# A change to a kernel

A Trainium2 kernel in raw Bass. Each change is traced through the code before it is run; then its result is given, and at the end why.

## The inputs

From the reference program:

~~~python
D_MODEL = 2048
BATCH = 1
SEQ = 256
DEPTH = 1
PLE_DIM = 256
D_FF = 5632
EPS = 1e-6
MLA_HEADS = 8
QK_NOPE = 128
QK_ROPE = 64
QK_HEAD = QK_NOPE + QK_ROPE
V_HEAD = 128
Q_LORA = 512
KV_LORA = 256
ROPE_BASE = 10000.0
Q_BLOCK = 128
MLA_OUT = MLA_HEADS * V_HEAD
MLA_IN = Q_LORA + KV_LORA + QK_ROPE
RWKV_HEAD = 64
RWKV_HEADS = 16
RWKV_DIM = RWKV_HEADS * RWKV_HEAD
DECAY_LORA = 64
AAA_LORA = 64
GATE_LORA = 128
GN_EPS = 64e-5
RWKV_IN = 3 * RWKV_DIM + DECAY_LORA + AAA_LORA + GATE_LORA
D_MIX = MLA_OUT + RWKV_DIM
D_IN = MLA_IN + RWKV_IN
kernel_name = "hymba_mla_rwkv7_macaron_ple"
~~~

The reference program's inputs, by name, type and shape:

~~~text
x: float32 [1, 256, 2048]
p: float32 [1, 1, 256, 256]
norm_ffn1: float32 [1, 2048]
w1_gate: float32 [1, 2048, 5632]
w1_up: float32 [1, 2048, 5632]
w1_down: float32 [1, 5632, 2048]
norm_mix: float32 [1, 2048]
w_in: float32 [1, 2048, 4160]
q_a_norm: float32 [1, 512]
w_q_b: float32 [1, 512, 1536]
kv_a_norm: float32 [1, 256]
w_kv_b: float32 [1, 256, 2048]
q_norm: float32 [1, 192]
k_norm: float32 [1, 192]
mu_shift: float32 [1, 3328]
w0: float32 [1, 1024]
w_w2: float32 [1, 64, 1024]
a0: float32 [1, 1024]
w_a2: float32 [1, 64, 1024]
w_g2: float32 [1, 128, 1024]
k_k: float32 [1, 1024]
k_a: float32 [1, 1024]
r_k: float32 [1, 16, 64]
ln_x_w: float32 [1, 1024]
ln_x_b: float32 [1, 1024]
w_out: float32 [1, 2048, 2048]
norm_ffn2: float32 [1, 2048]
w2_gate: float32 [1, 2048, 5632]
w2_up: float32 [1, 2048, 5632]
w2_down: float32 [1, 5632, 2048]
norm_ple: float32 [1, 2048]
w_ple_gate: float32 [1, 2048, 2048]
w_ple_proj: float32 [1, 256, 2048]
~~~

## The kernel

This version passes the check below. Parts that the changes do not touch are left out, as marked.

~~~python
from collections import namedtuple
from contextlib import ExitStack
import numpy as np
import concourse.bass as bass
from concourse import mybir
F32 = mybir.dt.float32
F32R = mybir.dt.float32r
U32 = mybir.dt.uint32
ALU = mybir.AluOpType
ACT = mybir.ActivationFunctionType
X_AXIS = mybir.AxisListType.X
P = 128
SEQ, D, FF, PLE = 256, 2048, 5632, 256
TT = SEQ // P
KD = D // P
HEADS, NOPE, ROPE, VH = 8, 128, 64, 128
# ... lines 17 to 20 left out
RH, RN = 16, 64
# ... lines 22 to 26 left out
CHUNK = 64
NCHUNK = SEQ // CHUNK
COLS = 512
BLK = 2048
NFF = FF // COLS
FKT = COLS // P
RAW, WHI, WLO = 3, 3, 2
# ... lines 34 to 36 left out
WIN_CHUNKS = [(0, Q_LORA), (Q_LORA, KV_LORA + ROPE), (MLA_IN + 3 * RD, LORA)] + \
             [(MLA_IN + COLS * j, COLS) for j in (0, 2, 4, 1, 3, 5)]
NEARLY = 3
QB = WIN + 4 * NEARLY
KVB = QB + HEADS * QK // COLS
WIN2 = KVB + 2
# ... lines 43 to 48 stand in the diff
def win_block(ci):
    return WIN + 4 * ci if ci < NEARLY else WIN2 + 4 * (ci - NEARLY)
def block_width(n):
# ... lines 52 to 90 left out
def hybrid_layer(nc, table, w, out):
    where = constant_table()[1]
    ctx = ExitStack()
    with ctx:
# ... lines 95 to 110 left out
        whi = sb("whi", [P, WHI, BLK], F32R)
        wlo = sb("wlo", [P, WLO, BLK], F32R)
        x = sb("x_resid", [P, TT, D])
        xT_hi = sb("xT_hi", [P, KD, SEQ], F32R)
        xT_lo = sb("xT_lo", [P, KD, SEQ], F32R)
        HT = base[0]
        hT_hi = sb("hT_hi", [P, FKT, SEQ], F32R)
        hT_lo = sb("hT_lo", [P, FKT, SEQ], F32R)
# ... lines 119 to 173 left out
        vv = sb("vv", [P, TT, 256])
# ... lines 175 to 180 left out
        X = sb("X", [P, 8, CHUNK], at=HT)
# ... lines 182 to 185 left out
        AB = sb("AB", [P, 8, 2 * CHUNK])
        AK = sb("AK", [P, 8, 2 * CHUNK])
        Y = sb("Y", [P, 8, RN])
        W1T = sb("W1T", [P, 2, TT, P])
        U = sb("U", [P, TT, 256])
        S = sb("S", [P, 2, RN])
        SP = sb("SP", [P, 2, RN])
        oo = sb("oo", [P, TT, 256])
        tmp = sb("tmp", [P, TT, 256])
        og = sb("og", [P, TT, 256])
# ... lines 196 to 223 left out
        PS = ctx.enter_context(nc.psum_tensor("PS", [P, 8, COLS], F32))
        ident = const("ident")
# ... lines 226 to 232 left out
        hi_ready, lo_ready, block_used = map(sem, ("hi_ready", "lo_ready", "block_used"))
# ... lines 234 to 250 left out
        PT_ready, attended, ho_ready, head_hi, heads_out = map(sem, ("PT_ready", "attended", "ho_ready", "head_hi", "heads_out"))
# ... lines 252 to 255 left out
        norm_used, front_ready, v_handed, turned, AR_a, AR_v = map(
# ... lines 257 to 259 left out
        ab_done, ak_done, ab_ready, ak_ready = map(sem, ("ab_done", "ak_done", "ab_ready", "ak_ready"))
        xinit, inv_q, inv_qs, inv_x = map(sem, ("xinit", "inv_q", "inv_qs", "inv_x"))
        low_ready, up_ready = sem("low_ready"), sem("up_ready")
        y_done, y_ready, w1_done, w1_ready, w2_done, w2_ready = map(
            sem, ("y_done", "y_ready", "w1_done", "w1_ready", "w2_done", "w2_ready"))
        ws_done, u_ready, rs_done, rs_copied, ds_done, s_ready, ou_done, ou_read = map(
            sem, ("ws_done", "u_ready", "rs_done", "rs_copied", "ds_done", "s_ready", "ou_done", "ou_read"))
        o_ready, o_turned = sem("o_ready"), sem("o_turned")
        proj_evac, p_loaded, p_turned, p_hi, p_ready, gate_ready, y_added, stored, first_tile_done = map(
            sem, ("proj_evac", "p_loaded", "p_turned", "p_hi", "p_ready", "gate_ready", "y_added", "stored", "first_tile_done"))
        block = ctx.enter_context(nc.Block())
        def f32(t):
            return t.bitcast(F32)
        READ_FFN1, READ_OUT, READ_FFN2 = 2, 2 + 4 * NFF, 6 + 4 * NFF
        def load_block(sp, n, src, it=0):
            kt, c = src.shape[1], src.shape[2]
            if n >= RAW:
                sp.wait_ge(lo_ready, n - RAW + 1 + 12 * it)
            sp.dma_start(raw[:, n % RAW, 0:kt * c].rearrange("p (k c) -> p k c", k=kt), src).then_inc(
                raw_loaded[n % RAW], 16)
        def split_hi(act, n, it=0):
            if n >= BLOCKS:
                return
            wd = block_width(n)
            act.wait_ge(raw_loaded[n % RAW], 16 * (n // RAW + 1) + 64 * it)
            if n >= WHI:
                act.wait_ge(block_used, n - WHI + 1 + 12 * it)
            nc.scalar.activation(whi[:, n % WHI, 0:wd], raw[:, n % RAW, 0:wd], ACT.Copy).then_inc(hi_ready, 1)
        def split_lo(dve, n, it=0):
            if n >= BLOCKS:
                return
            wd = block_width(n)
            dve.wait_ge(hi_ready, n + 1 + 12 * it)
            if n >= WLO:
                dve.wait_ge(block_used, n - WLO + 1 + 12 * it)
            nc.vector.tensor_tensor(wlo[:, n % WLO, 0:wd], raw[:, n % RAW, 0:wd], f32(whi[:, n % WHI, 0:wd]),
                                    ALU.subtract).then_inc(lo_ready, 1)
        def products(pe, n, hi, lo, kts, banks, cols, first, last, it=0):
            pe.wait_ge(lo_ready, n + 1 + 12 * it)
            wd = cols * len(banks)
            for j, kt in enumerate(kts):
                for t in range(TT):
                    for g in range(len(banks)):
                        acc = PS[:, banks[g][t], 0:cols]
                        c = slice(j * wd + g * cols, j * wd + (g + 1) * cols)
                        st, en = first and j == 0, last and j == len(kts) - 1
                        a, b = hi[:, kt, t * P:(t + 1) * P], lo[:, kt, t * P:(t + 1) * P]
                        nc.tensor.matmul(acc, a, whi[:, n % WHI, c], start=st, stop=False)
                        nc.tensor.matmul(acc, a, wlo[:, n % WLO, c], start=False, stop=False)
                        ins = nc.tensor.matmul(acc, b, whi[:, n % WHI, c], start=False, stop=en)
            ins.then_inc(block_used, 1)
# ... lines 311 to 325 left out
        def xT_parts_hi(act, k, units):
            for u in units:
                act.wait_ge(xT_turned, 8 * k + u + 1)
                for j in range(2):
                    kt = 2 * u + j
                    ins = nc.scalar.activation(xT_hi[:, kt, :], PS[:, turn_bank(k, u), j * SEQ:(j + 1) * SEQ], ACT.Copy,
                                               scale=gains[:, 16 * k + kt:16 * k + kt + 1])
                ins.then_inc(xT_hi_ready, 1)
        def xT_parts_lo(dve, k, units):
            for u in units:
                dve.wait_ge(xT_hi_ready, 8 * k + u + 1)
                for j in range(2):
                    kt = 2 * u + j
# ... lines 339 to 347 left out
        def h_turn(pe, f, i, it=0, b=6):
# ... lines 349 to 356 left out
        def down(pe, f, n, i, it=0, last=False, turn_next=False):
# ... lines 358 to 368 left out
        def first_products(pe):
            for j in range(FKT):
                pe.wait_ge(first_lo_ready if j < FKT // 2 else lo_ready, 1)
# ... lines 372 to 377 left out
            ins.then_inc(block_used, 1)
        def pe_columns(pe, f, n, i, it=0, turn_next=False):
# ... lines 380 to 386 left out
        def pe_ffn(pe, f, B):
# ... lines 388 to 396 left out
            if f == 0:
# ... lines 398 to 400 left out
                nc.tensor.transpose(PS[:, 7, 0:70], gain_rows[:, :], ident[0:70, 0:70]).then_inc(gains_turned, 1)
# ... lines 402 to 407 left out
        def silu(act, f, B, it=0):
            act.wait_ge(block_used, B + 4 + 12 * it)
# ... lines 410 to 412 left out
        def hT_part_hi(act, f, i, it=0, dst=None, b=6):
            act.wait_ge(h_turned, NFF * f + i + 1 + it)
            nc.scalar.activation((dst or hT_hi)[:, :, :].rearrange("p (b j) s -> p b (j s)", b=2), PS[:, b:b + 2, :],
                                 ACT.Copy).then_inc(hT_hi_ready, 1)
        def act_start(act):
            nc.scalar.activation(gate_step[:, 2:3], gains[:, 0:1], ACT.Copy).then_inc(table_loaded, 1)
            xT_parts_hi(act, 0, (0, 1))
            act.wait_ge(raw_loaded[0], 16)
            for c, done in ((slice(0, BLK // 2), first_hi_ready), (slice(BLK // 2, BLK), hi_ready)):
                nc.scalar.activation(whi[:, 0, c], raw[:, 0, c], ACT.Copy).then_inc(done, 1)
# ... lines 423 to 457 left out
        def hidden(dve, f, n, i, it=0):
            dve.wait_ge(silu_ready, NFF * f + i + 1 + it)
            dve.wait_ge(block_used, n + 12 * it)
# ... lines 461 to 464 left out
        def hT_part_lo(dve, f, i, it=0, dst=None, hi=None, b=6):
            dve.wait_ge(hT_hi_ready, NFF * f + i + 1 + it)
# ... lines 467 to 475 stand in the diff
            ins.then_inc(banks_read, 1)
        def dve_start(dve):
            xT_parts_lo(dve, 0, (0, 1))
            for c, begun, done in ((slice(0, BLK // 2), first_hi_ready, first_lo_ready), (slice(BLK // 2, BLK), hi_ready, lo_ready)):
                dve.wait_ge(begun, 1)
                nc.vector.tensor_tensor(wlo[:, 0, c], raw[:, 0, c], f32(whi[:, 0, c]), ALU.subtract).then_inc(done, 1)
# ... lines 482 to 484 left out
        def dve_columns(dve, f, n, i, it=0):
# ... lines 486 to 529 left out
        CHUNK_BANKS = [(4, 5), (6, 7)]
# ... lines 531 to 612 left out
        def z_out(act, ci):
            act.wait_ge(block_used, win_block(ci) + 4)
            cols = WIN_CHUNKS[ci][1]
# ... lines 616 to 622 left out
        def act_w_in(act):
            xT_parts_hi(act, 1, (4, 5))
            def lat_hi_parts(kts):
                for kt in kts:
                    dst = hT_hi[:, kt, :] if kt < 4 else kvT_hi[:, kt - 4, :]
                    ins = nc.scalar.activation(dst, PS[:, kt // 2, (kt % 2) * SEQ:(kt % 2 + 1) * SEQ], ACT.Copy,
                                               scale=gains[:, 64 + kt:65 + kt])
# ... lines 630 to 655 left out
            for j in range(3):
                act.wait_ge(block_used, QB + j + 1)
# ... lines 658 to 662 left out
            for half in range(2):
                act.wait_ge(block_used, KVB + half + 1)
                for g in range(2):
                    for t in range(TT):
                        c = (2 * half + g) * COLS
                        ins = nc.scalar.activation(kv[:, t, c:c + COLS], PS[:, 4 * half + 2 * g + t, :], ACT.Copy,
                                                   scale=rstd[:, 10 + t:11 + t])
# ... lines 670 to 718 left out
        def factor(dve, col, n, per_dim):
# ... lines 720 to 732 left out
        def dve_w_in(dve, front, with_decay):
            xT_parts_lo(dve, 1, (4, 5))
            def lat_lo_parts(kts):
                dve.wait_ge(lat_hi, 1 + kts[0] // 4)
                for kt in kts:
                    hi, lo = (hT_hi, hT_lo) if kt < 4 else (kvT_hi, kvT_lo)
# ... lines 739 to 882 left out
        def act_exps(act, it):
            for i, sc in enumerate((sc0, sc1)):
                act.wait_ge(neg_max, 2 * it + i + 1)
                for hh in range(4):
                    ins = nc.scalar.activation(sc[:, hh, :], sc[:, hh, :], ACT.Exp, bias=mx[:, i, hh:hh + 1],
                                               scale=ssq[:, 0, i, 4 * it + hh:4 * it + hh + 1], accum_out=den[:, i, hh:hh + 1])
# ... lines 889 to 919 left out
        def dve_q(dve):
            dve.wait_ge(q_squares, 2 * HEADS)
            nc.vector.tensor_scalar(ssq[:, 0, :, :], ssq[:, 0, :, :], 1.0 / QK, EPS, ALU.mult, ALU.add).then_inc(qk_var, 1)
# ... lines 923 to 940 left out
        GROUPS = RH // 4
# ... lines 942 to 960 left out
        def pool_aux(pool):
# ... lines 962 to 984 left out
            pool.wait_ge(block_used, QB + 3)
# ... lines 986 to 1004 left out
        def pool_rwkv(pool):
# ... lines 1006 to 1013 left out
            def finish(r):
                pool.wait_ge(out_centred, r + 1)
                if r:
                    pool.wait_ge(heads_out, 2 + r)
                g.tensor_tensor(og[:, :, :], oo[:, :, :], bc_t(lnc[:, 0, :]), ALU.mult).then_inc(norm_used, 1)
# ... lines 1019 to 1027 left out
                g.tensor_tensor(og[:, :, :], og[:, :, :], out_gate(r), ALU.mult).then_inc(o_ready, 1)
# ... lines 1029 to 1043 left out
        def gate_loads(engine, r):
            gc, wl3 = GC[r % 2], WL[r % 2]
            cols = bass.ds(256 * r, 256)
            for k, (m, b) in enumerate((("w_w2", "w0"), ("w_a2", "a0"))):
                engine.dma_start(wl3[0:64, k, :], w[m][:, cols]).then_inc(loaded(r)[0], 16)
                engine.dma_start(wl3[64:65, k, :], w[b][cols].unsqueeze(0)).then_inc(loaded(r)[0], 16)
            engine.dma_start(wl3[:, 2, :], w["w_g2"][:, cols]).then_inc(loaded(r)[0], 16)
            for k, name in enumerate(("k_k", "k_a", "r_k")):
                v = w[name] if name != "r_k" else w[name].rearrange("h n -> (h n)")
                engine.dma_start(gc[:, k, :], v[cols].unsqueeze(0).broadcast_to([P, 256])).then_inc(loaded(r)[0], 16)
        def norm_loads(sp, r):
            for k, name in enumerate(("ln_x_w", "ln_x_b")):
                sp.dma_start(lnc[:, k, :], w[name][bass.ds(256 * r, 256)].unsqueeze(0).broadcast_to([P, 256])).then_inc(norm_loaded, 16)
        def sp_rwkv(sp):
            sp.wait_ge(block_used, WOUT)
            sp.wait_ge(z_stored, 48)
            z_loads(sp, 1)
            gate_loads(sp, 1)
            sp.wait_ge(attended, 2)
            norm_loads(sp, 0)
            for r in range(1, GROUPS):
                if r < GROUPS - 1:
                    sp.wait_ge(z_stored, 96)
                    sp.wait_ge(v_handed, r)
                    sp.wait_ge(bonus_ready, r)
                    sp.wait_ge(front_ready, 4 * r)
                    z_loads(sp, r + 1)
                    gate_loads(sp, r + 1)
                sp.wait_ge(norm_used, r)
                norm_loads(sp, r)
            sp.wait_ge(lora_out, 5 * GROUPS)
            sp.wait_ge(bonus_ready, GROUPS)
        LOADS = 16 * (3 + 5 + 3)
        INV = LEVELS[1:]
# ... lines 1078 to 1090 left out
        def pe_gates(pe, r, part):
# ... lines 1092 to 1100 left out
            for t in range(TT):
# ... lines 1102 to 1108 left out
                elif part == 3:
# ... lines 1110 to 1113 left out
                elif part == 4:
                    pe.wait_ge(exps_ready, 5 * r + 3)
                    ins = nc.tensor.matmul(two, lora_t[:, 2, t * P:(t + 1) * P], wl3[:, 2, :], start=True, stop=True)
# ... lines 1117 to 1123 stand in the diff
                pe.wait_ge(AR_a, 3 * r + 1)
            if k == 3 and r:
                pe.wait_ge(rs_copied, 3 * r)
            for pr in range(2):
                for t in range(TT):
                    ins = nc.tensor.transpose(PS[:, TURN_BANKS[k], (2 * pr + t) * P:(2 * pr + t + 1) * P],
                                              (alpha, R_, B_, Kd)[k][:, t, pr * P:(pr + 1) * P], ident)
            ins.then_inc(turned, 1)
        def half(k):
            return slice(k * CHUNK, (k + 1) * CHUNK)
        def head(t, pr, par):
            return 4 * t + 2 * pr + par, slice((2 * pr + par) * RN, (2 * pr + par + 1) * RN)
        def score_products(bank, left):
            for t in range(TT):
                for pr in range(2):
                    for c in range(2):
                        for par in range(2):
                            tokens = slice(t * P + c * CHUNK, t * P + (c + 1) * CHUNK)
# ... lines 1142 to 1153 left out
        def by_chunks(bank, s, out_col, a, a_cols, b, start=True, stop=True):
            for c in range(2):
                ins = nc.tensor.matmul(PS[half(c), bank, out_col:out_col + CHUNK], a[half(c), s, a_cols], b[half(c)],
                                       start=start, stop=stop)
            return ins
        def pe_inverse(pe, r, levels):
            for n in levels:
                last = n == len(INV) - 1
                for h in range(2):
                    pe.wait_ge(low_ready, 9 * r + (1 if n == 0 else 2 * n + h))
                    for s, *_ in systems(4 * h, 4 * h + 4):
                        ins = by_chunks(HALF_BANKS[h][0], s, (s % 4) * CHUNK, AB, half(0), XT[:, s, :])
# ... lines 1166 to 1168 left out
                for h in range(2):
                    pe.wait_ge(inv_qs, 10 * r + 2 * n + h + 1)
                    pe.wait_ge(up_ready, 11 * r + (1 if n == 0 else 2 * n + h))
                    for s, *_ in systems(4 * h, 4 * h + 4):
# ... lines 1173 to 1185 stand in the diff
            pe.wait_ge(v_handed, r + 1)
            for s, t, pr, par in systems():
                sy, cc = head(t, pr, par)
                ins = by_chunks(0, sy, t * 256 + cc.start, AK, half(0), vv[:, t, cc])
            ins.then_inc(y_done, 1)
        def act_y(act, r):
# ... lines 1192 to 1202 stand in the diff
                    for c in range(2):
                        for par in range(2):
                            sy, cc = head(t, pr, par)
                            ins = nc.tensor.matmul(PS[half(par), 4 + c, (2 * pr + t) * CHUNK:(2 * pr + t + 1) * CHUNK],
                                                   alpha[half(c), t, cc], X[half(c), sy, :], start=True, stop=True)
            ins.then_inc(w1_done, 1)
            if nxt is not None:
                pe.wait_ge(exps_ready, 5 * nxt + 5)
# ... lines 1211 to 1216 stand in the diff
                    for pr, par, out_cols, cc in pairs:
# ... lines 1218 to 1233 stand in the diff
                        pe.wait_ge(w2_ready, 2 * r + 1)
                    for pr, par, out_cols, cc in pairs:
# ... lines 1236 to 1248 stand in the diff
                    turn(pe, nxt, 0)
# ... lines 1250 to 1270 stand in the diff
            pe_inverse(pe, 0, EARLY)
            for it in range(GROUPS):
                nxt = it + 1 if it < GROUPS - 1 else None
                pe_inverse(pe, it, LATER)
                if it:
                    pe_out(pe, it - 1)
# ... lines 1277 to 1287 stand in the diff
            act.wait_ge(lora_out, GATE_PARTS * r + part + 1)
            one, two = PS[:, gate_bank(r, 0), :], PS[:, gate_bank(r, 1), :]
            if part == 0:
                for src, dst in ((one, fr(r).sigw), (two, fr(r).aa)):
                    nc.scalar.activation(dst[:, :, :], tiles(src), ACT.Tanh, scale=0.5).then_inc(gates_ready, 1)
            elif part == 1:
                nc.scalar.activation(fr(r).pinv[:, :, :], tiles(one), ACT.Exp, bias=const("half_from_inv"), scale=-1.0).then_inc(exps_ready, 1)
# ... lines 1295 to 1300 left out
            else:
                if r >= 3:
                    act.wait_ge(o_ready, r - 2)
                nc.scalar.activation(out_gate(r), tiles(two), ACT.Copy).then_inc(exps_ready, 1)
        def act_alpha(act, r):
            act.wait_ge(turned, 4 * r + 1)
            nc.scalar.activation(ART[:, :, :, 0, :], PS[:, 3, :].rearrange("p (a t c) -> p a t c", a=2, t=TT), ACT.Copy).then_inc(AR_a, 1)
        def act_scores(act, r, before):
            act.wait_ge(turned, 4 * r + 3)
            nc.scalar.activation(BT[:, :, :], PS[:, 3, :].rearrange("p (a c) -> p a c", a=2), ACT.Copy).then_inc(AR_a, 1)
            act.wait_ge(turned, 4 * r + 4)
            nc.scalar.activation(KT[:, :, :], PS[:, 2, :].rearrange("p (a c) -> p a c", a=2), ACT.Copy).then_inc(AR_a, 1)
# ... lines 1313 to 1318 stand in the diff
                act_gates(act, r + 1, part)
        def act_square_key(act, r):
            act.wait_ge(kk_scaled, r + 1)
            nc.scalar.activation(tmp[:, :, :], fr(r).kk[:, :, :], ACT.Square).then_inc(kk_squared, 1)
        def act_square_out(act, r):
            act.wait_ge(out_centred, r + 1)
            nc.scalar.activation(tmp[:, :, :], oo[:, :, :], ACT.Square).then_inc(out_squared, 1)
        def act_inverse(act, r, levels):
            for n in levels:
                l = INV[n]
                for h in range(2):
                    act.wait_ge(inv_q, 10 * r + 2 * n + h + 1)
                    nc.scalar.activation(even_cols(Q[:, 4 * h:4 * h + 4, :], l),
                                         even_cols(PS[:, HALF_BANKS[h][0], 0:256].rearrange("p (s c) -> p s c", s=4), l),
                                         ACT.Copy).then_inc(inv_qs, 1)
                if n == 3 and 0 < r < GROUPS - 1:
# ... lines 1335 to 1338 left out
                    act_square_key(act, 1)
                if n == 0 and r:
# ... lines 1341 to 1360 stand in the diff
                    act.wait_ge(s_ready, 3 * r + c)
                    for pr in range(2):
                        ins = nc.scalar.activation(SP[:, pr, :], S[:, pr, :], ACT.Copy, scale=pc[:, r % 2, pr, c:c + 1])
                    ins.then_inc(decayed, 1)
# ... lines 1365 to 1381 stand in the diff
            z_out(act, NCH - 1)
            act_heads_hi(act)
            act_inverse(act, 0, EARLY)
            for it in range(GROUPS):
                nxt = it + 1 if it < GROUPS - 1 else None
                act_inverse(act, it, LATER)
                act_state(act, it, nxt)
                if nxt is not None:
# ... lines 1390 to 1395 stand in the diff
            def chain(ins):
                link(dve, ins)
# ... lines 1398 to 1439 left out
            def with_decay(r, k):
                aa, sigw, pin, pinv, pex, kk, bb, k2, tmn = fr(r)
                o, a, b = ((alpha, pex, kk[:, :, :]), (R_, pin, ZZ[r % 2][:, :, 0, :]), (B_, pinv, bb[:, :, :]), (Kd, pinv, k2[:, :, :]))[k]
                v.tensor_tensor(o[:, :, :], a[:, :, :], b, ALU.mult).then_inc(front_ready, 1)
# ... lines 1444 to 1449 left out
            def scores(r):
# ... lines 1451 to 1460 left out
                v.copy_predicated(odd_cols(X[:, :, :], 1), joins(1, 0, 8), odd_cols(AB[:, :, 0:CHUNK], 1)).then_inc(up_ready, 1)
                dve.wait_ge(up_ready, 11 * r + 1)
                flip(XT, X, 0, 8).then_inc(low_ready, 1)
# ... lines 1464 to 1466 left out
            def inverse(r, levels, nxt, before, heads=False):
                for n in levels:
                    l, last = INV[n], n == len(INV) - 1
                    for h in range(2):
# ... lines 1471 to 1474 left out
                        if last:
                            v.copy_predicated(odd_cols(X[:, mine, :], l), joins(l, 0, 4), odd_cols(src, l)).then_inc(up_ready, 1)
                        else:
                            v.copy_predicated(even_cols(XT[:, mine, :], l), joins(l, 1, 4), even_cols(src, l)).then_inc(low_ready, 1)
                            dve.wait_ge(low_ready, 9 * r + 2 * n + h + 2)
                            flip(X, XT, 4 * h, 4 * h + 4).then_inc(up_ready, 1)
                        if r and (n, h) == (2, 1):
                            front(r, "bonus")
                        if nxt is not None and h == 1:
                            for step in {2: ("key", "key share"), 3: ("key sum", "own key"), 4: ("unit key",)}[n]:
# ... lines 1485 to 1490 stand in the diff
                        if before is not None and (n, h) == (0, 1):
                            out_spread(before)
                            front(r, "read")
                        if before is not None and (n, h) == (1, 1):
                            front(r, "read gain")
                            front(r, "read sum")
            def state(r, nxt):
                dve.wait_ge(w2_ready, 2 * r + 2)
                for c in range(NCHUNK):
                    rows = slice((c % 2) * CHUNK, (c % 2 + 1) * CHUNK)
                    if c:
                        u = U[rows, c // 2, :].rearrange("p (pr par n) -> p par pr n", pr=2, par=2)
                        dve.wait_ge(ws_done, 3 * r + c)
                        v.tensor_tensor(u, u, PS[rows, 4:6, 0:P].rearrange("p b (pr n) -> p b pr n", pr=2),
                                        ALU.subtract).then_inc(u_ready, 1)
                    if nxt is not None and c:
                        with_decay(nxt, c - 1 if c < NCHUNK - 1 else NCHUNK - 1)
                    if c < NCHUNK - 1:
                        dve.wait_ge(ds_done, 3 * r + c + 1)
                        if c == 0:
                            v.tensor_tensor(S[:, :, :], PS[:, 0, 0:P].rearrange("p (pr n) -> p pr n", pr=2),
                                            pc[:, r % 2, :, 0:1].broadcast_to([P, 2, RN]), ALU.mult).then_inc(s_ready, 1)
                        else:
                            dve.wait_ge(decayed, 2 * r + c)
                            for pr in range(2):
                                ins = v.scalar_tensor_tensor(S[:, pr, :], PS[:, 0, pr * RN:(pr + 1) * RN], pc[:, r % 2, pr, c:c + 1],
                                                             SP[:, pr, :], ALU.mult, ALU.add)
                            ins.then_inc(s_ready, 1)
# ... lines 1519 to 1533 stand in the diff
                o_ = oo[:, :, :]
                chain(v.reduce_sum(hsg[:, 0, :], by_head(o_), axis=X_AXIS))
                chain(v.tensor_scalar(hsg[:, 0, :], hsg[:, 0, :], 1.0 / RN, None, ALU.mult))
                v.tensor_tensor(by_head(o_), by_head(o_), per_head(hsg[:, 0, :]), ALU.subtract).then_inc(out_centred, 1)
            def out_spread(r):
                if r == GROUPS - 1:
                    dve.wait_ge(out_centred, r + 1)
                    tt(tmp[:, :, :], oo[:, :, :], oo[:, :, :], ALU.mult)
# ... lines 1542 to 1544 left out
                v.tensor_scalar(hsg[:, 1, :], hsg[:, 1, :], 1.0 / RN, GN_EPS, ALU.mult, ALU.add).then_inc(out_var, 1)
            def out_last(r):
                dve.wait_ge(norm_used, r + 1)
                dve.wait_ge(out_pow, r + 1)
                tt(by_head(og[:, :, :]), by_head(og[:, :, :]), per_head(hsg[:, 1, :]), ALU.mult)
                tt(og[:, :, :], og[:, :, :], bonus[:, r % 2, :, :], ALU.add)
                dve.wait_ge(exps_ready, 5 * r + 5)
# ... lines 1552 to 1558 stand in the diff
            chain(v.memset(Q[:, :, :], 0.0))
            reads_out(0)
            scores(0)
            inverse(0, EARLY, None, None, True)
            for it in range(GROUPS):
                nxt = it + 1 if it < GROUPS - 1 else None
                inverse(it, LATER, nxt, None)
                state(it, nxt)
                if nxt is not None:
# ... lines 1568 to 1570 left out
                if nxt is not None:
                    scores(nxt)
                    out_centre(it)
# ... lines 1574 to 1581 stand in the diff
            return w[name].rearrange("(k p) n -> p k n", p=P)[:, k0:k1, c:c + n]
        def last_products(pe):
            n = GATE + 15
            pe.wait_ge(lo_ready, n + 1)
            for t in range(TT):
                for j in range(4):
                    acc, c = PS[:, CHUNK_BANKS[1][t], :], slice(j * COLS, (j + 1) * COLS)
                    a, b = xT_hi[:, 12 + j, t * P:(t + 1) * P], xT_lo[:, 12 + j, t * P:(t + 1) * P]
# ... lines 1590 to 1592 left out
                ins.then_inc((first_tile_done, block_used)[t], 1)
        @block.sync
        def _(sp):
            sp.dma_start(ident, table[:, 0:P]).then_inc(ident_loaded, 16)
# ... lines 1597 to 1619 left out
            def w_in_loads(chunks):
                for ci in chunks:
                    c, n = WIN_CHUNKS[ci]
                    for s in range(4):
                        load_block(sp, win_block(ci) + s, cols_of("w_in", c, n, 4 * s, 4 * s + 4))
            w_in_loads(range(NEARLY))
            for j in range(3):
                load_block(sp, QB + j, cols_of("w_q_b", j * COLS, COLS, 0, 4))
# ... lines 1628 to 1638 stand in the diff
            for j in range(4):
                for s in range(4):
                    load_block(sp, GATE + 4 * j + s, cols_of("w_ple_gate", j * COLS, COLS, 4 * s, 4 * s + 4))
# ... lines 1642 to 1645 left out
            for k, (t, c) in enumerate(LAST_PIECES):
# ... lines 1647 to 1650 left out
        def _(pool):
# ... lines 1652 to 1658 left out
            pool.wait_ge(heads_out, 2 + GROUPS)
# ... lines 1660 to 1664 left out
        def _(pe):
            pe.wait_ge(ident_loaded, 16)
            pe.wait_ge(gain_loaded, 16)
            nc.tensor.transpose(PS[:, 7, 0:16], gain_rows[0:16, :], ident[0:16, 0:16]).then_inc(gains_turned, 1)
            pe_ffn(pe, 0, FFN1)
# ... lines 1670 to 1676 stand in the diff
                if n == 14:
                    pe.wait_ge(banks_read, READ_OUT + 3)
                    turn_x(pe, 2, range(2))
                if n == 8:
                    pe.wait_ge(p_loaded, 16)
                    for kt in range(2):
                        for t in range(TT):
                            ins = nc.tensor.transpose(PS[:, 0, kt * SEQ + t * P:kt * SEQ + (t + 1) * P], p_in[:, t, kt * P:(kt + 1) * P], ident)
                    ins.then_inc(p_turned, 1)
            pe.wait_ge(p_ready, 1)
# ... lines 1687 to 1692 left out
            for j in range(4):
                if j >= 2:
                    pe.wait_ge(gate_ready, j - 1)
                for s in range(4):
# ... lines 1697 to 1704 left out
                    else:
                        products(pe, GATE + 4 * j + s, xT_hi, xT_lo, range(4 * s, 4 * s + 4), [CHUNK_BANKS[j % 2]], COLS, s == 0, s == 3)
                    if j == 0 and s < 2:
                        turn_x(pe, 3, (2 * s + 4, 2 * s + 5))
        @block.scalar
        def _(act):
            act.wait_ge(banks_read, 1)
# ... lines 1712 to 1718 stand in the diff
                    nc.scalar.activation(hT_hi[:, 0:2, :], PS[:, 0, :].rearrange("p (k s) -> p k s", k=2), ACT.Copy).then_inc(p_hi, 1)
            act.wait_ge(block_used, WOUT + 16)
            xT_parts_hi(act, 2, range(2))
            for half in range(2):
                split_hi(act, PROJ + half + 2)
                act.wait_ge(block_used, PROJ + half + 1)
# ... lines 1725 to 1730 left out
            def gate_out(j):
                act.wait_ge(block_used, GATE + 4 * j + 4)
                if j >= 2:
                    act.wait_ge(y_added, j - 1)
                for t in range(TT):
                    ins = nc.scalar.activation(gate_s[:, j % 2, t, :], PS[:, CHUNK_BANKS[j % 2][t], :], ACT.Sigmoid,
                                               scale=rstd[:, 6 + t:7 + t])
# ... lines 1738 to 1749 left out
            for t, c in LAST_PIECES:
                act.wait_ge((first_tile_done, block_used)[t], (1, GATE + 16)[t])
                nc.scalar.activation(gate_s[:, 1, t, c.start - D + COLS:c.stop - D + COLS],
                                     PS[:, CHUNK_BANKS[1][t], c.start - D + COLS:c.stop - D + COLS],
                                     ACT.Sigmoid, scale=rstd[:, 6 + t:7 + t]).then_inc(gate_ready, 1)
        @block.vector
        def _(dve):
            dve.wait_ge(gains_turned, 1)
            nc.vector.tensor_copy(gains[:, 0:16], PS[:, 7, 0:16]).then_inc(banks_read, 1)
# ... lines 1759 to 1773 stand in the diff
            dve_ffn(dve, 1, FFN2)
            def add_y(j):
                dve.wait_ge(gate_ready, j + 1)
                c = slice(j * COLS, (j + 1) * COLS)
                link(dve, nc.vector.tensor_tensor(gate_s[:, j % 2, :, :], gate_s[:, j % 2, :, :], proj[:, :, c], ALU.mult))
                nc.vector.tensor_tensor(x[:, :, c], x[:, :, c], gate_s[:, j % 2, :, :], ALU.add).then_inc(y_added, 1)
            for s in range(16):
                split_lo(dve, GATE + s + 1)
# ... lines 1782 to 1788 left out
            for k, (t, c) in enumerate(LAST_PIECES):
# ... lines 1790 to 1792 left out
                nc.vector.tensor_tensor(x[:, t, c], x[:, t, c], g, ALU.add).then_inc(y_added, 1)
# ... lines 1794 to 1813 left out
~~~

## The check

Each version is built for the chip and then run in the instruction-level simulator with its race detector on. The run must end, and the outputs must be finite and agree with the reference within bounds. A version can fail by a data race, a semaphore race, a deadlock, NaN or inf, wrong values, a read of memory that it has not written, or a refusal by the build. The simulator fills memory that was never written with NaN and refuses most reads of bytes that still belong to an earlier tile.

## Change 1, to the kernel above

~~~diff
--- before.py
+++ after.py
@@ -43,6 +43,7 @@
 LATE = 4 * (len(WIN_CHUNKS) - NEARLY)
 WOUT = WIN2 + LATE
 PROJ = WOUT + 16
+OUT_ORDER = [(0, 0), (0, 1), (1, 0), (1, 1), (0, 2), (0, 3), (1, 2), (1, 3)] + [(j, s) for j in (2, 3) for s in range(4)]
 FFN2 = PROJ + 2
 GATE = FFN2 + FFN_BLOCKS
 BLOCKS = GATE + 16
@@ -467,9 +468,9 @@
             nc.vector.tensor_tensor((dst or hT_lo)[:, :, :].rearrange("p (b j) s -> p b (j s)", b=2), PS[:, b:b + 2, :],
                                     f32((hi or hT_hi)[:, :, :]).rearrange("p (b j) s -> p b (j s)", b=2),
                                     ALU.subtract).then_inc(hT_ready, 1)
-        def update_x(dve, n, j, factor, it=0):
+        def update_x(dve, n, j, factor, it=0, b=None):
             dve.wait_ge(block_used, n + 1 + 12 * it)
-            b = 4 + 2 * (j % 2)
+            b = 4 + 2 * (j % 2) if b is None else b
             for t in range(TT):
                 ins = nc.vector.scalar_tensor_tensor(x[:, t, j * COLS:(j + 1) * COLS], PS[:, b + t, :], factor,
                                                      x[:, t, j * COLS:(j + 1) * COLS], ALU.mult, ALU.add)
@@ -1117,7 +1118,13 @@
             ins.then_inc(lora_out, 1)
         def systems(lo=0, hi=8):
             return [(s, s // 4, (s // 2) % 2, s % 2) for s in range(lo, hi)]
-        TURN_BANKS, READ_BANKS = (3, 0, 3, 2), (1, 2)
+        TURN_BANKS = (3, 0, 3, 2)
+        def read_banks(r):
+            return (1, 7) if r == GROUPS - 1 else (1, 2)
+        def inner(r, t):
+            return (6, 256 * t) if r == GROUPS - 1 else (6 + t, 0)
+        def out_bank(r):
+            return 1 if r >= GROUPS - 2 else 3
         def turn(pe, r, k):
             pe.wait_ge(front_ready, 4 * r + k + 1)
             if k == 2:
@@ -1173,13 +1180,15 @@
                         a, b = (Q, X) if last else (X, Q)
                         ins = by_chunks(HALF_BANKS[h][1], s, (s % 4) * CHUNK, a, half(0), b[:, s, :])
                     ins.then_inc(inv_x, 1)
+                if r == GROUPS - 1 and n in STEPS_LEVELS:
+                    w_out_steps(pe, *STEPS_LEVELS[n])
                 if n == len(INV) - 2:
                     pe_y(pe, r)
-        def own_tokens(pe, t):
+        def own_tokens(pe, r, t):
             for pr in range(2):
                 for par in range(2):
                     sy, cc = head(t, pr, par)
-                    ins = by_chunks(6 + t, sy, cc.start, AB, half(1), U[:, t, cc], start=False, stop=(pr, par) == (1, 1))
+                    ins = by_chunks(inner(r, t)[0], sy, inner(r, t)[1] + cc.start, AB, half(1), U[:, t, cc], start=False, stop=(pr, par) == (1, 1) and (t == 1 or r < GROUPS - 1))
             ins.then_inc(ou_done, 1)
         def pe_y(pe, r):
             pe.wait_ge(ak_ready, 2 * r + 2)
@@ -1192,11 +1201,13 @@
             act.wait_ge(y_done, r + 1)
             nc.scalar.activation(Y[:, :, :].rearrange("p s c -> p (s c)"), PS[:, 0, :], ACT.Copy).then_inc(y_ready, 1)
         def pe_state(pe, r, nxt):
+            if nxt is None:
+                w_out_steps(pe, *STEPS_Y)
             pe.wait_ge(y_ready, r + 1)
             for t in range(TT):
                 pe.wait_ge(up_ready, 11 * r + 10 + t)
                 for s, _, pr, par in systems(4 * t, 4 * t + 4):
-                    ins = by_chunks(6 + t, s, head(t, pr, par)[1].start, X, half(0), Y[:, s, :])
+                    ins = by_chunks(inner(r, t)[0], s, inner(r, t)[1] + head(t, pr, par)[1].start, X, half(0), Y[:, s, :])
                 ins.then_inc(w2_done, 1)
             for t in range(TT):
                 for pr in range(2):
@@ -1211,6 +1222,8 @@
             for c in range(NCHUNK):
                 t, rows = c // 2, half(c % 2)
                 pairs = [(pr, par, slice(pr * RN, (pr + 1) * RN), head(t, pr, par)[1]) for pr in range(2) for par in range(2)]
+                if nxt is None and c in STEPS_S:
+                    w_out_steps(pe, *STEPS_S[c])
                 if c:
                     pe.wait_ge(w1_ready, r + 1)
                     pe.wait_ge(s_ready, 3 * r + c)
@@ -1218,16 +1231,20 @@
                         ins = nc.tensor.matmul(PS[rows, 4 + par, out_cols], W1T[half(par), pr, t, rows], S[half(par), pr, :],
                                                start=True, stop=True)
                     ins.then_inc(ws_done, 1)
+                if c == 1 and nxt is None:
+                    pe.wait_ge(heads_out, 2 + r)
                 if c == 2:
                     pe.wait_ge(rs_copied, 3 * r + 1)
                 for pr, par, _, cc in pairs if c else ():
-                    ins = nc.tensor.matmul(PS[rows, READ_BANKS[par], (2 * t + pr) * RN:(2 * t + pr + 1) * RN],
+                    ins = nc.tensor.matmul(PS[rows, read_banks(r)[par], (2 * t + pr) * RN:(2 * t + pr + 1) * RN],
                                            ART[half(par), pr, t, 1, rows], S[half(par), pr, :], start=True, stop=True)
                 if c % 2:
                     ins.then_inc(rs_done, 1)
                 if c < NCHUNK - 1:
                     for pr, par, out_cols, cc in pairs:
                         nc.tensor.matmul(PS[half(par), 0, out_cols], Kd[rows, t, cc], vv[rows, t, cc], start=pr == 0, stop=False)
+                    if nxt is None and c in STEPS_U:
+                        w_out_steps(pe, *STEPS_U[c])
                     if c:
                         pe.wait_ge(u_ready, 3 * r + c)
                     else:
@@ -1236,13 +1253,14 @@
                         ins = nc.tensor.matmul(PS[half(par), 0, out_cols], B_[rows, t, cc], U[rows, t, cc], start=False, stop=pr == 1)
                     ins.then_inc(ds_done, 1)
                 if c < 2:
-                    pe.wait_ge(w2_ready, 2 * r + c + 1)
+                    pe.wait_ge(w2_ready, 2 * r + (2 if nxt is None else c + 1))
                     for pr in range(2):
                         for par in range(2):
                             sy, cc = head(c, pr, par)
-                            by_chunks(6 + c, sy, cc.start, AK, half(1), vv[:, c, cc], start=(pr, par) == (0, 0), stop=False)
+                            by_chunks(inner(r, c)[0], sy, inner(r, c)[1] + cc.start, AK, half(1), vv[:, c, cc],
+                                      start=(pr, par) == (0, 0) and inner(r, c)[1] == 0, stop=False)
                 if c == 2:
-                    own_tokens(pe, 0)
+                    own_tokens(pe, r, 0)
                 if nxt is not None and c == 2:
                     if r:
                         pe.wait_ge(heads_out, 2 + r)
@@ -1250,21 +1268,46 @@
             if nxt is not None:
                 turn(pe, nxt, 1)
                 turn(pe, nxt, 2)
+            if nxt is None:
+                w_out_steps(pe, *STEPS_OWN)
             pe.wait_ge(u_ready, 3 * r + 3)
-            own_tokens(pe, 1)
+            own_tokens(pe, r, 1)
             if nxt is not None:
                 turn(pe, nxt, 3)
         def pe_out(pe, r):
             pe.wait_ge(o_ready, r + 1)
             if r + 2 < GROUPS:
                 pe.wait_ge(exps_ready, 5 * r + 15)
+            elif r + 2 == GROUPS:
+                pe.wait_ge(ak_ready, 2 * GROUPS)
+            else:
+                pe.wait_ge(heads_out, 1 + GROUPS)
             for pr in range(2):
                 for t in range(TT):
-                    ins = nc.tensor.transpose(PS[:, 3, (2 * pr + t) * P:(2 * pr + t + 1) * P], og[:, t, pr * P:(pr + 1) * P], ident)
+                    ins = nc.tensor.transpose(PS[:, out_bank(r), (2 * pr + t) * P:(2 * pr + t + 1) * P], og[:, t, pr * P:(pr + 1) * P], ident)
             ins.then_inc(o_turned, 1)
+        OUT_BANKS = [(2, 3), (6, 7), (4, 5), (6, 7)]
         def w_out_block(pe, n):
-            j, s = n // 4, n % 4
-            products(pe, WOUT + n, xT_hi, xT_lo, range(4 * s, 4 * s + 4), [CHUNK_BANKS[j % 2]], COLS, s == 0, s == 3)
+            j, s = OUT_ORDER[n]
+            products(pe, WOUT + n, xT_hi, xT_lo, range(4 * s, 4 * s + 4), [OUT_BANKS[j]], COLS, s == 0, s == 3)
+        def w_out_steps(pe, lo, hi):
+            for k in range(lo, hi):
+                n, m = k // 24, k % 24
+                j, s = OUT_ORDER[n]
+                if m == 0:
+                    pe.wait_ge(hi_ready, WOUT + n + 1)
+                if m == 16:
+                    pe.wait_ge(lo_ready, WOUT + n + 1)
+                i, t = (m // 4, (m // 2) % 2) if m < 16 else ((m - 16) // 2, m % 2)
+                kt, c = 4 * s + i, slice(i * COLS, (i + 1) * COLS)
+                a = (xT_lo if m < 16 and m % 2 else xT_hi)[:, kt, t * P:(t + 1) * P]
+                b = (whi[:, (WOUT + n) % WHI, c] if m < 16 else wlo[:, (WOUT + n) % WLO, c])
+                ins = nc.tensor.matmul(PS[:, OUT_BANKS[j][t], 0:COLS], a, b, start=s == 0 and i == 0 and m % 2 == 0 and m < 16,
+                                       stop=False)
+                if m == 23:
+                    ins.then_inc(block_used, 1)
+        STEPS_SCORES, STEPS_LEVELS, STEPS_Y = (0, 7), {0: (7, 11), 1: (11, 14), 2: (14, 16)}, (16, 18)
+        STEPS_U, STEPS_S, STEPS_OWN, STEPS_REST = {1: (20, 22), 2: (24, 26)}, {1: (18, 20), 2: (22, 24), 3: (26, 28)}, (28, 30), (30, 72)
         def pe_rwkv(pe):
             pe_scores(pe, 0)
             pe.wait_ge(z_evac, NCH)
@@ -1277,11 +1320,12 @@
                 pe_state(pe, it, nxt)
                 if nxt is not None:
                     pe_scores(pe, nxt)
+                    if nxt == GROUPS - 1:
+                        w_out_steps(pe, *STEPS_SCORES)
                     pe_inverse(pe, nxt, EARLY)
-            w_out_block(pe, 0)
-            w_out_block(pe, 1)
+            w_out_steps(pe, *STEPS_REST)
             pe_out(pe, GROUPS - 1)
-            w_out_block(pe, 2)
+            w_out_steps(pe, 72, 96)
         def tiles(a):
             return a.rearrange("p (t c) -> p t c", t=TT)
         def act_gates(act, r, part):
@@ -1313,6 +1357,9 @@
             if before is not None:
                 act.wait_ge(ou_done, 2 * before + 2)
             nc.scalar.activation(X[:, :, :], const("ident_chunk").unsqueeze(1).broadcast_to([P, 8, CHUNK]), ACT.Copy).then_inc(xinit, 1)
+            if r == GROUPS - 1:
+                act.wait_ge(front_ready, 4 * GROUPS)
+                split_hi(act, WOUT)
             act.wait_ge(*loaded(r))
             nc.scalar.activation(vv[:, :, :], ZZ[r % 2][:, :, 2, :], ACT.Copy).then_inc(v_handed, 1)
             for part in ahead(r, -1):
@@ -1341,20 +1388,20 @@
                     act_square_out(act, r - 1)
                 if n == len(INV) - 2:
                     act_y(act, r)
-                if r == GROUPS - 1 and n == 2:
-                    act.wait_ge(front_ready, 4 * GROUPS)
-                    split_hi(act, WOUT)
                 if r == GROUPS - 1 and n == 4:
                     act.wait_ge(bonus_ready, GROUPS)
                     split_hi(act, WOUT + 1)
         def act_state(act, r, nxt):
+            if nxt is None:
+                act_out(act, r - 1)
             for t in range(TT):
-                act.wait_ge(w2_done, 2 * r + t + 1)
-                nc.scalar.activation(U[:, t, :], PS[:, 6 + t, 0:256], ACT.Copy, scale=-1.0).then_inc(w2_ready, 1)
+                b, col = inner(r, t)
+                act.wait_ge(w2_done, 2 * r + (2 if nxt is None else t + 1))
+                nc.scalar.activation(U[:, t, :], PS[:, b, col:col + 256], ACT.Copy, scale=-1.0).then_inc(w2_ready, 1)
             act.wait_ge(w1_done, r + 1)
             nc.scalar.activation(W1T[:, :, :, :].rearrange("p a t (c n) -> p c (a t) n", c=2),
                                  PS[:, 4:6, 0:256].rearrange("p c (x n) -> p c x n", x=4), ACT.Copy).then_inc(w1_ready, 1)
-            if r:
+            if r and nxt is not None:
                 act_out(act, r - 1)
             for c in range(1, NCHUNK):
                 if c < NCHUNK - 1:
@@ -1365,17 +1412,23 @@
                 if c % 2:
                     act.wait_ge(rs_done, 2 * r + c // 2 + 1)
                     tokens = half(1) if c == 1 else slice(0, P)
-                    nc.scalar.activation(oo[tokens, c // 2, :].rearrange("p (pr par n) -> p par pr n", pr=2, par=2),
-                                         PS[tokens, 1:3, (c // 2) * P:(c // 2 + 1) * P].rearrange("p b (pr n) -> p b pr n", pr=2),
-                                         ACT.Copy).then_inc(rs_copied, 1)
+                    into, cols = oo[tokens, c // 2, :].rearrange("p (pr par n) -> p par pr n", pr=2, par=2), slice((c // 2) * P, (c // 2 + 1) * P)
+                    if nxt is None:
+                        for par in range(2):
+                            ins = nc.scalar.activation(into[:, par, :, :], PS[tokens, read_banks(r)[par], cols].rearrange("p (pr n) -> p pr n", pr=2),
+                                                       ACT.Copy)
+                        ins.then_inc(rs_copied, 1)
+                    else:
+                        nc.scalar.activation(into, PS[tokens, 1:3, cols].rearrange("p b (pr n) -> p b pr n", pr=2),
+                                             ACT.Copy).then_inc(rs_copied, 1)
                 if c == 3:
-                    act.wait_ge(ou_done, 2 * r + 1)
+                    act.wait_ge(ou_done, 2 * r + (2 if nxt is None else 1))
                     nc.scalar.activation(oo[half(0), 0, :], PS[half(0), 6, 0:256], ACT.Copy).then_inc(rs_copied, 1)
                 if nxt is not None and c == 2:
                     act_alpha(act, nxt)
         def act_out(act, r):
             act.wait_ge(o_turned, r + 1)
-            nc.scalar.activation(xT_hi[:, bass.ds(2 * r + HEADS, 2), :], PS[:, 3, :].rearrange("p (a s) -> p a s", a=2),
+            nc.scalar.activation(xT_hi[:, bass.ds(2 * r + HEADS, 2), :], PS[:, out_bank(r), :].rearrange("p (a s) -> p a s", a=2),
                                  ACT.Copy).then_inc(head_hi, 1)
         def act_rwkv(act):
             act_scores(act, 0, None)
@@ -1390,6 +1443,7 @@
                     act_scores(act, nxt, it)
                     act_inverse(act, nxt, EARLY)
             split_hi(act, WOUT + 2)
+            split_hi(act, WOUT + 3)
             act_out(act, GROUPS - 1)
         def dve_rwkv(dve):
             v = nc.vector
@@ -1485,6 +1539,8 @@
                                 front(nxt, step)
                         elif n in LATER[1:] and h == 1:
                             dve.wait_ge(front_ready, 4 * GROUPS)
+                            if last:
+                                out_lo(r - 1)
                             split_lo(dve, WOUT + n - LATER[1])
                         if heads and h == 1:
                             dve_heads_lo(dve, n)
@@ -1519,15 +1575,16 @@
                     if c == 0 and nxt is not None:
                         front(nxt, "learned")
                         dve.wait_ge(exps_ready, 5 * nxt + 5)
-                    if c == 1 and r:
+                    if c == 1 and r and nxt is not None:
                         out_lo(r - 1)
                     if c == 2 and nxt is not None:
                         with_decay(nxt, 2)
             def add_inner(r, t):
                 dve.wait_ge(rs_copied, 3 * r + t + 1)
-                dve.wait_ge(ou_done, 2 * r + t + 1)
+                dve.wait_ge(ou_done, 2 * r + (2 if r == GROUPS - 1 else t + 1))
                 tokens = half(1) if t == 0 else slice(0, P)
-                v.tensor_tensor(oo[tokens, t, :], oo[tokens, t, :], PS[tokens, 6 + t, 0:256], ALU.add).then_inc(ou_read, 1)
+                b, col = inner(r, t)
+                v.tensor_tensor(oo[tokens, t, :], oo[tokens, t, :], PS[tokens, b, col:col + 256], ALU.add).then_inc(ou_read, 1)
             def out_centre(r):
                 dve.wait_ge(ou_read, 2 * r + 2)
                 dve.wait_ge(rs_copied, 3 * r + 3)
@@ -1552,7 +1609,7 @@
                 v.tensor_tensor(og[:, :, :], og[:, :, :], out_gate(r), ALU.mult).then_inc(o_ready, 1)
             def out_lo(r):
                 dve.wait_ge(head_hi, 3 + r)
-                v.tensor_tensor(xT_lo[:, bass.ds(2 * r + HEADS, 2), :], PS[:, 3, :].rearrange("p (a s) -> p a s", a=2),
+                v.tensor_tensor(xT_lo[:, bass.ds(2 * r + HEADS, 2), :], PS[:, out_bank(r), :].rearrange("p (a s) -> p a s", a=2),
                                 f32(xT_hi[:, bass.ds(2 * r + HEADS, 2), :]), ALU.subtract).then_inc(heads_out, 1)
             dve_w_in(dve, front, with_decay)
             dve.wait_ge(block_used, QB + 3)
@@ -1574,8 +1631,9 @@
                     inverse(nxt, EARLY, None, it)
             out_centre(GROUPS - 1)
             out_spread(GROUPS - 1)
+            split_lo(dve, WOUT + 2)
             out_last(GROUPS - 1)
-            split_lo(dve, WOUT + 2)
+            split_lo(dve, WOUT + 3)
             out_lo(GROUPS - 1)
         LAST_PIECES = [(0, slice(D - COLS, D)), (1, slice(D - COLS, D - COLS // 2)), (1, slice(D - COLS // 2, D))]
         def cols_of(name, c, n, k0, k1):
@@ -1628,11 +1686,10 @@
             for j in range(2):
                 load_block(sp, KVB + j, cols_of("w_kv_b", 2 * j * COLS, 2 * COLS, 0, 2))
             w_in_loads(range(NEARLY, NCH))
-            for j in range(4):
-                for s in range(4):
-                    if (j, s) == (0, 2):
-                        sp_rwkv(sp)
-                    load_block(sp, WOUT + 4 * j + s, cols_of("w_out", j * COLS, COLS, 4 * s, 4 * s + 4))
+            for n, (j, s) in enumerate(OUT_ORDER):
+                if n == 2:
+                    sp_rwkv(sp)
+                load_block(sp, WOUT + n, cols_of("w_out", j * COLS, COLS, 4 * s, 4 * s + 4))
             for j in range(2):
                 load_block(sp, PROJ + j, cols_of("w_ple_proj", 2 * j * COLS, 2 * COLS, 0, 2))
             ffn_loads(FFN2, "w2_gate", "w2_up", "w2_down")
@@ -1670,7 +1727,7 @@
             pe_w_in(pe)
             pe_rwkv(pe)
             pe.wait_ge(heads_out, 2 + GROUPS)
-            for n in range(3, 16):
+            for n in range(4, 16):
                 if n in (8, 12):
                     pe.wait_ge(banks_read, READ_OUT + n // 4 - 1)
                 w_out_block(pe, n)
@@ -1712,7 +1769,7 @@
             act_ffn(act, 0, FFN1)
             act_w_in(act)
             act_rwkv(act)
-            for s in range(1, 16):
+            for s in range(2, 16):
                 split_hi(act, WOUT + s + 2)
                 if s == 8:
                     act.wait_ge(p_turned, 1)
@@ -1759,15 +1816,15 @@
             dve.wait_ge(banks_read, 1)
             dve_ffn(dve, 0, FFN1)
             dve_rwkv(dve)
-            for j in range(4):
-                for s in range(4):
-                    if 4 * j + s >= 2:
-                        split_lo(dve, WOUT + 4 * j + s + 1)
-                    if 4 * j + s == 9:
-                        dve.wait_ge(p_hi, 1)
-                        nc.vector.tensor_tensor(hT_lo[:, 0:2, :], PS[:, 0, :].rearrange("p (k s) -> p k s", k=2), f32(hT_hi[:, 0:2, :]),
-                                                ALU.subtract).then_inc(p_ready, 1)
-                update_x(dve, WOUT + 4 * j + 3, j, 1.0)
+            for n in range(16):
+                if n >= 3:
+                    split_lo(dve, WOUT + n + 1)
+                if n == 9:
+                    dve.wait_ge(p_hi, 1)
+                    nc.vector.tensor_tensor(hT_lo[:, 0:2, :], PS[:, 0, :].rearrange("p (k s) -> p k s", k=2), f32(hT_hi[:, 0:2, :]),
+                                            ALU.subtract).then_inc(p_ready, 1)
+                if OUT_ORDER[n][1] == 3:
+                    update_x(dve, WOUT + n, OUT_ORDER[n][0], 1.0, b=OUT_BANKS[OUT_ORDER[n][0]][0])
             split_lo(dve, PROJ + 1)
             xT_parts_lo(dve, 2, range(2))
             split_lo(dve, PROJ + 2)
~~~

### Trace

1. The hunks in order:
- `OUT_ORDER`: new block order, (0,0),(0,1),(1,0),(1,1),(0,2),(0,3),(1,2),(1,3), then j=2,3.
- `update_x`: optional bank `b`.
- `read_banks`, `inner`, `out_bank`: group 3 reads through banks (1,7) and keeps both inner tiles in bank 6 (columns 0 and 256). Groups 2 and 3 turn their output in bank 1.
- `pe_inverse`, `own_tokens`, `pe_state`: steps inserted, group 3 uses bank 6 twice, new waits on `heads_out` and `w2_ready`.
- `pe_out`: two new wait branches.
- `OUT_BANKS` = (2,3),(6,7),(4,5),(6,7). `w_out_steps` issues 24 matmuls a block. The step tables cover 0 to 72, then 72 to 96.
- `pe_rwkv`: STEPS_SCORES, STEPS_REST, `pe_out`, block 3.
- ACT: `split_hi(WOUT)` moves to `act_scores`, `act_out(2)` moves to the head of `act_state(3)`, read copies are split, and `split_hi(WOUT + 3)` is added.
- DVE: `out_lo(2)` moves into the last inverse level, `add_inner` uses bank 6 twice, and `split_lo(WOUT+2)` and `(WOUT+3)` move.
- SP loads and the tail loops follow the new order.

2. Step coverage. Scores give 0-7, levels 7-11, 11-14 and 14-16, Y 16-18. In `pe_state`, c=1 gives 18-20 then 20-22, c=2 gives 22-24 then 24-26, c=3 gives 26-28, then OWN 28-30 and REST 30-72. Each k occurs once and in order. Block 0 ends at k=23, block 1 at k=47, block 2 at k=71, block 3 at k=95. The PE tail starts at 4, ACT at WOUT+4 and DVE at WOUT+4, so the counts agree.

3. Within a block, m=0..15 uses `whi` with i = m//4, t = (m//2)%2, and `xT_lo` for odd m. m=16..23 uses `wlo` with `xT_hi`. All three products appear for four k tiles and two t. `start` is true for s=0, m=0 (t=0) and m=2 (t=1). Blocks with s>0 accumulate, and each j opens its two banks once. Block 1 covers kt 4..7 and (1,1) the same. The tiles of groups 0 to 3 sit at 8..15, so only blocks with s≥2 need them, and these are n≥4, after `heads_out, 2 + GROUPS`. Closed.

4. Does a wait cycle arise? `out_lo(2)` waits `head_hi` 5, which `act_out(2)` gives at the head of `act_state(3)` after `o_turned` 3. `pe_out(2)` follows `pe_inverse(3, LATER)`, whose last products need only DVE work issued before `out_lo(2)`. The DVE's last `copy_predicated` also precedes it. PE at c=1 waits `heads_out` 5, which is `out_lo(2)`. `split_lo(WOUT+2)` waits `block_used` WOUT+1, reached at k=23. Block 2 at m=16 waits `lo_ready` WOUT+3, which is that split. `split_lo(WOUT+3)` waits `block_used` WOUT+2, reached at k=47, and comes after `out_last(3)`, while `pe_out(3)` needs only `o_ready`. No cycle.

5. Banks 2 and 3 from step 0. Group 2's reads used bank 2. `turn(3, 3)` waits `rs_copied` 9, so all three copies of group 2 are over. Bank 3 last held the B turn of group 3, copied by ACT into `BT`. The lines of `pe_scores` that wait for `BT` and `KT` are left out, though the score products consume both. Nothing printed contradicts the order.

6. Bank 1. `pe_out(2)` writes it, ACT and then DVE read it, and `heads_out` 5 precedes the c=1 read products into it. `pe_out(3)` writes bank 1 after `o_ready` 4. That follows `out_centre`, which waits `rs_copied` 12. Closed.

7. Bank 6 with two inner tiles. The w2 products use `start=True` on disjoint columns, and the Trainium skill's PSUM page says a start clears bits, not data, so both results stand. ACT waits `w2_done` 8 for either read. The next group starts once, at c=0 (pr,par)=(0,0), after `w2_ready` 8. The c=1 products find clear bits in columns 256..511 and overwrite. `own_tokens` accumulates, and the readers wait `ou_done` 8. The values hold.

8. Readers of bank 6 after `ou_done` 8. ACT runs `oo[half(0), 0, :]` from `PS[half(0), 6, 0:256]`, which makes `rs_copied` 12. DVE's `add_inner(3, 1)` waits `rs_copied` 11 and `ou_done` 8, then reads `PS[0:128, 6, 256:512]`. Nothing orders those two, and they share quadrants 0 and 1 of bank 6. The PSUM page of the Trainium skill counts two reads by different engines there as a collision. Before the change t=1 stood in bank 7. Whether the simulator flags read against read is not established by the printed lines.

9. Who next writes bank 6? Block n=2 is `OUT_ORDER[2] = (1, 0)`, with banks (6,7). At k=48, m=0, t=0, PE issues a matmul into `PS[:, 6, 0:512]` with `start=True`, inside STEPS_REST. Does it wait for DVE's `add_inner` reads of bank 6? The waits before it on PE, after `own_tokens(3, 1)`, are these:
- k=40: `lo_ready` WOUT+2, which is `split_lo(WOUT+1)`, issued in the inverse's level 4, before `state(3)`.
- k=48: `hi_ready` WOUT+3, which is `split_hi(WOUT + 2)` on ACT.

10. Could `hi_ready` WOUT+3 carry the DVE order? That split waits `raw_loaded` for WOUT+2 and `block_used` WOUT. The load waits `lo_ready` WOUT and follows `sp_rwkv`, whose last waits are `lora_out` and `bonus_ready` GROUPS; `bonus_ready` is already needed by `split_hi(WOUT+1)` at level 4. `norm_loads` goes no further than `norm_used` 3, group 2's. ACT after `act_inverse(3)` waits `o_turned`, `w2_done`, `w1_done`, `s_ready`, `rs_done` and `ou_done`. None follows `add_inner(3, ...)`. It does order ACT's own reads of banks 6 and 7, but not DVE's.

11. Could another semaphore help? `ou_read` is printed as waited only in `out_centre`, on DVE. `lo_ready` WOUT+3 would prove the reads are over, since `split_lo(WOUT + 2)` follows `out_centre(3)`. PE waits it only at m=16, k=64, after sixteen matmuls have overwritten banks 6 and 7. The calls of `add_inner` are in left-out lines, but the function waits `ou_done` 8, which PE gives in `own_tokens(3, 1)`, and PE then runs 28..48 without hearing from DVE that those reads are over. Correction: OWN's 28..30 stand before `own_tokens(3, 1)`, so the run between is 30..48. Eighteen matmuls make a time gap, not an order. DVE's reads of bank 6 and PE's write to the same bytes are unordered. The old order was safe: its first three blocks used banks (4,5), and bank 6 waited for `heads_out, 2 + GROUPS`.

12. The moved `split_hi(WOUT)` waits `front_ready` 16. It now precedes `front(r, "read")` at (0,1) on DVE. Whether `whi` shares bytes with front buffers stands in left-out lines, so this stays open. `out_lo(3)` and the tail `update_x` banks match `OUT_BANKS`. Block 8 opens (4,5), last read by W1T and `U` work long before. Block 12 opens (6,7) after `banks_read` READ_OUT+2, which is j=1's update. Closed.

13. The fault met first is the pair in bank 6 around `ou_done` 8: DVE's `add_inner(3, 1)` beside ACT's copy, if read pairs are checked. After it, and on every schedule without an order, comes PE's step 48 writing bank 6 against DVE's reads. Values would probably come out right in simulated time, so the detector would be what reports it. The forecast is a data race on PSUM bank 6.

Verdict before the run: it fails with a data race (chance of passing: 17 in 100).

### Result

The version failed with a data race.

~~~text
PsumBankConflict: PSUM bank conflict (core 0): DVE READ(PS) and the earlier Activation READ(PS) both use PSUM bank 6, partitions 0-31, and nothing orders them: the earlier instruction is Activation instruction #531 and engine DVE is only synchronized with Activation instructions through #530.
Prior Instruction I-7611 : ACT Activation wait:S[ou_done]>=8 out=[dt.float32@oo_120_set:[[512, 64], [1, 256]]] in=[dt.float32@PS_set+3072:[[4096, 64], [1, 256]], 0, 1, 0] func=ActivationFunctionType.Copy  update:S[rs_copied]++1
Current Instruction I-8972 : DVE TensorTensor wait:S[ou_done]>=8 out=[dt.float32@oo_120_set+256:[[512, 128], [1, 256]]] in=[dt.float32@oo_120_set+256:[[512, 128], [1, 256]], dt.float32@PS_set+3328:[[4096, 128], [1, 256]]] op=AluOpType.add  update:S[ou_read]++1
~~~

## Trying a fix

Step 8 found this: Activation I-7611 raises `rs_copied` to 12, while DVE I-8972, `add_inner(3, 1)`, waits only for 11; `ou_done` 8 orders neither read of bank 6. A repair needs that count, plus `ou_read` 8 before step 48's write, the second pair (steps 9 to 11).

~~~diff
--- before.py
+++ after.py
@@ -1297,4 +1297,6 @@
                 if m == 0:
                     pe.wait_ge(hi_ready, WOUT + n + 1)
+                    if (j, s) == (1, 0):
+                        pe.wait_ge(ou_read, 2 * GROUPS)
                 if m == 16:
                     pe.wait_ge(lo_ready, WOUT + n + 1)
@@ -1581,5 +1583,5 @@
                         with_decay(nxt, 2)
             def add_inner(r, t):
-                dve.wait_ge(rs_copied, 3 * r + t + 1)
+                dve.wait_ge(rs_copied, 3 * r + (3 if r == GROUPS - 1 and t == 1 else t + 1))
                 dve.wait_ge(ou_done, 2 * r + (2 if r == GROUPS - 1 else t + 1))
                 tokens = half(1) if t == 0 else slice(0, P)
~~~

`rs_copied` 12 places ACT's copy before the DVE read, and that copy needs only `rs_done` 8 and `ou_done` 8. `ou_read` 8 places both DVE reads before PE opens bank 6 at step 48; PE gives `ou_done` 8 earlier, so no cycle appears. Banks 0 to 3 in left-out lines remain a risk, as does a later reuse of banks in the reordered tail. Passing is more likely than not. Chance of passing: 84 in 100.

The patched version passed the check.

The run bears out the `rs_copied` 12 wait: the reported conflict is gone and no later one shows. It cures the fault by ordering the two reads; the patched version was not run on a chip. The `ou_read` 8 wait was never tested alone, so the run does not prove that it was needed. Given up are the overlap of the two reads and any start of step 48 before DVE's adds end. The wait for `ou_done` 8 does order both reads after PE's products; what it lacks is an order of one read against the other. The calls of `add_inner` stand in left-out lines, so that group 3 brings `ou_read` to 8 is read from `out_centre`, which waits for `2 * r + 2`.

## Why change 1 failed

Two engines may not touch one PSUM bank and quadrant with no order between them, reads included. The PSUM page of the Trainium skill gives this rule as measured, and the check applies it. If the two reads overlap in time on the hardware, the run ends with error 1004 and the reads can return wrong data. Before the change the second tile's own bank, 7, kept DVE's read away from ACT's.

The trace in hindsight. Step 8 decided it. Its open doubt, whether read against read is flagged, is settled by the message: yes. The expectation in step 13, that such a pair would come first if checked, holds too. Steps 9 to 11 traced a second pair, PE step 48 against DVE's reads; the failing run reported nothing on it, and the patched version orders it. Step 4 is wrong that `pe_out(3)` needs only `o_ready`: its last branch also waits for `heads_out` 5, which PE has already waited for at c=1, so no cycle follows. Step 12 is loose on `out_lo(3)`: it reads bank 1, which `out_bank` gives and `OUT_BANKS` does not hold. Steps 5 and 12 rested on left-out lines (`BT` and `KT` waits, buffers behind `front`); the result names neither, and the patched version passed with those lines unchanged.

To carry over. When a change packs two PSUM tiles into one bank, compare each access by one engine with those of the other engines to the same bank and quadrant, reads against reads included, and look for an order in each pair, direct or through other engines. Where a wait on a count gives the order, check that the count includes the increment of the access that must come first, or a later one that proves that access over. Check too that the next write to a quadrant of the bank is ordered after the reads there.
